# A change to a kernel

A Trainium2 kernel in Tile for eight cores. Each change is traced through the code before it is run; then its result is given, and at the end why.

## The inputs

From the reference program:

~~~python
D_MODEL = 1024
BATCH = 1
SEQ = 256
DEPTH = 2
N_Q_HEADS = 8
N_KV_HEADS = 2
GQA_GROUP = N_Q_HEADS // N_KV_HEADS
HEAD_DIM = 64
WINDOW = 128
WIN_BLOCK = 128
ROPE_THETA = 10000.0
MASK_VALUE = -1e30
HGRN_HEADS = 4
HGRN_KEY_DIM = 128
HGRN_VAL_DIM = 128
HGRN_CHUNK = 16
LOGF_MIN = -4.0
LB_FLOOR = 1e-30
N_GROUPS = 4
EXPERTS_PER_GROUP = 8
N_EXPERTS = N_GROUPS * EXPERTS_PER_GROUP
TOP_K = 2
D_EXPERT = 512
MOE_BLOCK = 128
NORM_EPS = 1e-6
ATTN_Q_W = N_Q_HEADS * HEAD_DIM
ATTN_KV_W = N_KV_HEADS * HEAD_DIM
HGRN_F_W = HGRN_HEADS * HGRN_KEY_DIM
HGRN_V_W = HGRN_HEADS * HGRN_VAL_DIM
SPLIT_SIZES = (ATTN_Q_W, ATTN_KV_W, ATTN_KV_W,
               HGRN_F_W, HGRN_F_W, HGRN_F_W, HGRN_V_W, HGRN_V_W,
               D_MODEL, D_MODEL)
IN_WIDTH = sum(SPLIT_SIZES)
kernel_name = "hybrid_swa_hgrn2_hmoe_encoder"
_drawn_inputs = setup_float32
def setup_float32(seed: int = 0) -> dict:
    key = jax.random.key(0)
    ks = jax.random.split(key, 18)
    f32 = jnp.float32
    nrm = lambda k, shape, scale: jax.random.normal(k, shape, f32) * scale
    return {
        "x": nrm(ks[0], (BATCH, SEQ, D_MODEL), 1.0),
        "attn_norm_g": 1.0 + nrm(ks[1], (DEPTH, D_MODEL), 0.02),
        "w_in": nrm(ks[2], (DEPTH, D_MODEL, IN_WIDTH), D_MODEL ** -0.5),
        "sink_logits": nrm(ks[3], (DEPTH, N_Q_HEADS), 0.5),
        "hgrn_lb_table": nrm(ks[4], (DEPTH, 2, HGRN_F_W), 0.5),
        "hgrn_norm_g": 1.0 + nrm(ks[5], (DEPTH, HGRN_V_W), 0.02),
        "w_up_attn": nrm(ks[6], (DEPTH, ATTN_Q_W, D_MODEL), ATTN_Q_W ** -0.5),
        "w_up_hgrn": nrm(ks[7], (DEPTH, HGRN_V_W, D_MODEL), HGRN_V_W ** -0.5),
        "w_out": nrm(ks[8], (DEPTH, D_MODEL, D_MODEL), D_MODEL ** -0.5),
        "ffn_norm_g": 1.0 + nrm(ks[9], (DEPTH, D_MODEL), 0.02),
        "w_router_group": nrm(ks[10], (DEPTH, D_MODEL, N_GROUPS), D_MODEL ** -0.5),
        "b_router_group": nrm(ks[11], (DEPTH, N_GROUPS), 0.01),
        "w_router_expert": nrm(ks[12], (DEPTH, N_GROUPS, D_MODEL, EXPERTS_PER_GROUP), D_MODEL ** -0.5),
        "b_router_expert": nrm(ks[13], (DEPTH, N_GROUPS, EXPERTS_PER_GROUP), 0.01),
        "w_expert_gate": nrm(ks[14], (DEPTH, N_EXPERTS, D_MODEL, D_EXPERT), D_MODEL ** -0.5),
        "w_expert_up": nrm(ks[15], (DEPTH, N_EXPERTS, D_MODEL, D_EXPERT), D_MODEL ** -0.5),
        "w_expert_down": nrm(ks[16], (DEPTH, N_EXPERTS, D_EXPERT, D_MODEL), D_EXPERT ** -0.5),
        "final_norm_g": 1.0 + nrm(ks[17], (D_MODEL,), 0.02),
    }
def setup_float32(seed=0):
    import zlib
    import numpy as np
    out = dict(_drawn_inputs(seed))
    spreads = {}
    factors = {'sink_logits': 8.0,
     'hgrn_norm_g': 3.063,
     'b_router_expert': 4.183,
     'final_norm_g': 8.206,
     'b_router_group': 2.853}
    for name, (base, spread) in spreads.items():
        noise = np.random.default_rng([zlib.crc32(name.encode()), seed]).standard_normal(out[name].shape)
        drawn = base * np.exp(spread * noise) if base else spread * noise
        out[name] = __import__('jax').numpy.asarray(drawn.astype(out[name].dtype))
    for name, factor in factors.items():
        out[name] = (out[name] * factor).astype(out[name].dtype)
    return out
def setup_inputs():
    return {k: jnp.asarray(v).astype(jnp.bfloat16) for k, v in setup_float32(0).items()}
~~~

## The kernel

This version passes the check below. Parts that the changes do not touch are left out, as marked.

~~~python
import contextlib
import numpy as np
from concourse import bass, mybir
AF = mybir.ActivationFunctionType
OP = mybir.AluOpType
AX = mybir.AxisListType
BF = mybir.dt.bfloat16
F32 = mybir.dt.float32
HF = mybir.dt.float16
U16 = mybir.dt.uint16
ALL = ("core_a", "core_b", "hbm")
GROUPS = [list(range(8))]
DEPTH = 2
CAP = 32
EPS = 1e-6
NEG = -1e30
def input_shard_spec():
    return {
        "sink_logits": (None, ALL),
        "hgrn_lb_table": (None, None, ("core_a", "core_b")),
        "hgrn_norm_g": (None, ALL),
        "w_up_attn": (None, None, ALL),
        "w_up_hgrn": (None, None, ALL),
        "w_out": (None, ALL, None),
        "w_expert_gate": (None, ALL, None, None),
        "w_expert_up": (None, ALL, None, None),
        "w_expert_down": (None, ALL, None, None),
    }
# ... lines 29 to 63 left out
def kernel(tc, ins, outs):
    nc = tc.nc
    V, S, PE, GP, SY = nc.vector, nc.scalar, nc.tensor, nc.gpsimd, nc.sync
# ... lines 67 to 69 left out
    with contextlib.ExitStack() as st:
        one = st.enter_context(tc.sbuf_pool(name="one", bufs=1))
# ... lines 72 to 75 left out
        def T(shape, dt, name):
            return one.tile(list(shape), dt, name=name)
        def L(shape, dt, name):
            return phase[0].tile(list(shape), dt, name=name)
        def PS(dt=F32):
            return psum.tile([128, 512 if dt == F32 else 1024], dt, name="ps")
        def sync_dep(later, earlier):
            tc.add_manual_dep(
                later.ins,
                earlier.ins.name,
                mybir.DependencyInfo(mybir.DependencyClass.Sync, mybir.DependencyReason.DATA),
                reason="order",
            )
        hot_ps = hot.tile([128, 512], F32, name="hot")
        def warm(n, after=None):
            for _ in range(n):
                m = PE.matmul(hot_ps[:, :], cst[:, 0:128], cst[:, 0:512], start=True, stop=True)
                if after is not None:
                    sync_dep(m, after)
        def shift(n, after):
            for _ in range(n):
                sync_dep(PE.matmul(hot_ps[0:1, 0:1], cst[0:1, 0:1], cst[0:1, 0:1], start=True, stop=True), after)
        chain = []
        def wdma(o, i, depth=4):
            d = SY.dma_start(out=o, in_=i)
            if len(chain) >= depth:
                tc.add_manual_dep(
                    d.ins,
                    chain[-depth].ins.name,
                    mybir.DependencyInfo(mybir.DependencyClass.Sync, mybir.DependencyReason.DATA),
                    reason="short weight queue",
                )
            chain.append(d)
# ... lines 109 to 116 left out
        def C(name):
            o, n = coff[name]
            return cst[:, o : o + n]
# ... lines 120 to 124 left out
        S.dma_start(out=small[0:8, :], in_=ins["attn_norm_g"][0].rearrange("(k p) -> k p", p=128))
        S.dma_start(out=small[8:12, :], in_=ins["hgrn_lb_table"].rearrange("l d p -> (l d) p"))
        S.dma_start(out=small[12:14, 64:128], in_=ins["hgrn_norm_g"][:, :])
# ... lines 128 to 153 left out
        def load_router(l):
            rg = T([128, 4, 2, 4], BF, "wrg")
            re = T([128, 4, 4, 2, 8], BF, "wre")
            wdma(
                rg[:].rearrange("p g c f -> p g (c f)"),
                ins["w_router_group"][l].rearrange("(g p c) f -> p g (c f)", g=4, c=2),
            )
            wdma(
                re[:].rearrange("p e g c f -> p (e g) (c f)"),
                ins["w_router_expert"][l].rearrange("e (g p c) f -> p (e g) (c f)", g=4, c=2),
            )
            rw.append((rg, re))
        def prep_router(l, after):
            rg, re = rw[l]
            rf = T([128, 4, 2, 36], F32, "wrf")
            sync_dep(S.copy(rf[:, :, :, 0:4], rg[:]), after)
            o = rf[:, :, :, 4:36].rearrange("p g c (e f) -> p (g c) e f", e=4)
            for e in range(4):
                sync_dep(S.copy(o[:, :, e, :], re[:, e].rearrange("p g c f -> p (g c) f")), after)
            wr.append(rf)
        def load_experts(l, kinds):
            for k in kinds:
                row = [wpool.tile([128, 4, 1024] if k == "down" else [128, 8, 512], BF, name="we") for _ in range(4)]
# ... lines 177 to 191 left out
        extras = [
            (sinkb[:], ins["sink_logits"].rearrange("l o -> o l").broadcast_to((128, 2))),
            (rows[:, 0, :], ins["attn_norm_g"][1].rearrange("(g f) -> g f", g=4)),
            (rows[:, 1:3, :], ins["ffn_norm_g"].rearrange("l (g f) -> g l f", g=4)),
            (rows[:, 3, :], ins["final_norm_g"].rearrange("(g f) -> g f", g=4)),
            (xb[:], ins["x"][0][bass.ds(pid * 32, 32), :].rearrange("t (g f) -> g t f", g=4)),
            (brow[:, :, 0:4], ins["b_router_group"][:, :].unsqueeze(0).broadcast_to((32, 2, 4))),
            (
                brow[:, :, 4:36],
                ins["b_router_expert"].rearrange("l g e -> l (g e)").unsqueeze(0).broadcast_to((32, 2, 32)),
            ),
        ]
        mhalf = T([128, 2], F32, "mhalf")
        V.memset(mhalf[:], -0.5)
        last_pow = [None]
        def rstd(src, n, cols, name, scale):
            v = L([n, cols], F32, name + "v")
            V.tensor_scalar(v[:], src, scale, EPS, OP.mult, OP.add)
            r = L([n, cols], F32, name + "r")
            last_pow[0] = GP.tensor_tensor(r[:], v[:], mhalf[0:n, 0:cols], OP.pow)
            return r
        junk = L([128, 8, 260], HF, "mya")[:].rearrange("p a b -> p (a b)")
        junk0, junk1 = junk[:, 0:1024], junk[:, 1024:2048]
        ss0 = L([128, 2], F32, "ss0")
        S.activation(junk0, xf[:, 0, :], AF.Square, accum_out=ss0[:, 0:1])
        V.scalar_tensor_tensor(junk1, xf[:, 1, :], 1.0, xf[:, 1, :], OP.mult, OP.mult, accum_out=ss0[:, 1:2])
        V.tensor_copy(identb[:], C("ident"))
        smallT = PS(BF)
        PE.transpose(smallT[:, 0:16], small[0:16, :], identb[0:16, 0:16])
        sc = T([128, 16], F32, "sc")
        V.tensor_copy(sc[:], smallT[:, 0:16])
        r0 = rstd(ss0[:], 128, 2, "n0", 1.0 / 1024)
        xn0 = L([128, 2, 1024], HF, "yrecv")
        warm(9)
        V.tensor_scalar(xn0[:, 0, :], xf[:, 0, :], r0[:, 0:1], None, OP.mult)
        V.tensor_scalar(xn0[:, 1, :], xf[:, 1, :], r0[:, 1:2], None, OP.mult)
        hT0 = L([128, 8, 256], HF, "mhT")
        for k4 in range(2):
            tp = PS(HF)
            for kk_ in range(4):
# ... lines 232 to 238 left out
            for kk_ in range(4):
                k = 4 * k4 + kk_
                if k % 2:
                    S.activation(hT0[:, k, :], tp[:, 256 * kk_ : 256 * kk_ + 256], AF.Copy, scale=sc[:, k : k + 1])
                else:
                    V.tensor_scalar(hT0[:, k, :], tp[:, 256 * kk_ : 256 * kk_ + 256], sc[:, k : k + 1], None, OP.mult)
        identf = T([128, 128], F32, "identf")
        sync_dep(GP.tensor_copy(identf[:], C("ident")), last_pow[0])
        samef = T([128, 128], F32, "samef")
        sync_dep(GP.tensor_copy(samef[:], C("same_tok")), last_pow[0])
        GP.tensor_scalar(ltm[:], C("ge"), -1.0, 1.0, OP.mult, OP.add)
        for a, n_ in enumerate(("ge", "le")):
            GP.tensor_scalar(bias_win[:, 128 * a : 128 * a + 128], C(n_), 1e30, -1e30, OP.mult, OP.add)
        ones1 = T([128, 1], F32, "ones1")
        GP.memset(ones1[:], 1.0)
        onesb = T([128, 128], HF, "onesb")
        GP.memset(onesb[:], 1.0)
        lbm = T([128, 2], F32, "lbm")
        V.tensor_tensor(lbm[:], sc[:, 8:10], sc[:, 10:12], OP.max)
        lbe = T([128, 4], F32, "lbe")
        V.tensor_tensor(lbe[:, 0:2], sc[:, 8:10], lbm[:], OP.subtract)
        V.tensor_tensor(lbe[:, 2:4], sc[:, 10:12], lbm[:], OP.subtract)
        S.activation(lbe[:], lbe[:], AF.Exp)
        lbs = T([128, 2], F32, "lbs")
        V.tensor_tensor(lbs[:], lbe[:, 0:2], lbe[:, 2:4], OP.add)
        V.reciprocal(lbs[:], lbs[:])
        lb = T([128, 2, 2], F32, "lb")
        V.memset(lb[:, 0, :], 0.0)
        V.tensor_tensor(lb[:, 1, :], lbe[:, 2:4], lbs[:], OP.mult)
        lbv = lb[:].rearrange("p a b -> p (a b)")
        fc = T([128, 4], F32, "fc")
        V.tensor_scalar(fc[:], lbv, -0.5, 0.5, OP.mult, OP.add)
        fa = T([128, 4], F32, "fa")
        V.tensor_scalar(fa[:], lbv, 1e-30, None, OP.max)
        V.tensor_tensor(fa[:], fa[:], fc[:], OP.add)
        e4 = float(np.exp(-4.0))
        fmin = T([128, 4], F32, "fmin")
        fci = T([128, 4], F32, "fci")
        V.tensor_scalar(fci[:], fc[:], 1e-30, None, OP.max)
        V.reciprocal(fci[:], fci[:])
        V.tensor_scalar(fmin[:], fa[:], -1.0, e4, OP.mult, OP.add)
        V.tensor_tensor(fmin[:], fmin[:], fci[:], OP.mult)
        ka = T([128, 4], F32, "ka")
        V.tensor_scalar(ka[:], fa[:], -0.5, 0.5, OP.mult, OP.add)
        kc = T([128, 4], F32, "kc")
        V.tensor_scalar(kc[:], fc[:], -0.5, None, OP.mult)
        gcol = T([128, 2], F32, "gcol")
        V.tensor_scalar(gcol[:], sc[:, 12:14], 0.5, None, OP.mult)
        kp = [[T([128, 4, 4, 32], BF, "kp%d%d" % (d, a)) for a in range(2)] for d in range(2)]
        for d in range(2):
            for a in range(2):
                GP.memset(kp[d][a][:], 0.0)
        at = [T([128, 2, 128], HF, "at%d" % d) for d in range(2)]
        for d in range(2):
            GP.memset(at[d][:], 0.0)
        xs = T([128, 2, 257], F32, "xs")
        GP.memset(xs[:, :, 0:1], 0.0)
        sinkf = T([128, 2], F32, "sinkf")
        gvec = T([128, 4, 256], BF, "gvec")
        gc = T([128, 2, 2, 4], F32, "gc")
        brf = T([32, 2, 36], F32, "brf")
        xr = T([128, 256], F32, "xr0")
        def late_constants(after):
            sync_dep(V.tensor_copy(xr[:], xb[:]), after)
            sync_dep(V.tensor_copy(brf[:], brow[:]), after)
            ps = PS()
            for l in range(2):
                for c in range(2):
                    o = 8 * l + 4 * c
                    PE.matmul(ps[:, o : o + 4], rows[:, 1 + l, c:256:2], identb[0:4, 0:4], start=True, stop=True)
            sync_dep(V.tensor_copy(gc[:].rearrange("p l c g -> p (l c g)"), ps[:, 0:16]), after)
            for i in range(4):
                ps = PS()
                PE.matmul(ps[:, 0:256], C("grp")[0:4, :], rows[:, i, :], start=True, stop=True)
                sync_dep(S.copy(gvec[:, i, :], ps[:, 0:256]), after)
        def norm_stat(x, name, hot_n=0):
            junk = L([128, 256], F32, "junk")
            ss = L([128, 1], F32, name + "ss")
            S.activation(junk[:], x[:], AF.Square, accum_out=ss[:])
            ps = PS()
            warm(hot_n, PE.matmul(ps[:, 0:1], samef[:], ss[:], start=True, stop=True))
            return rstd(ps[:, 0:1], 128, 1, name, 1.0 / 1024)
        def gather(dst, sends):
            with tc.collective(replica_groups=GROUPS, shared_outs=[dst], sems=1) as cc:
                (sem,) = cc.sems
                inc = 0
                for o, i, kw in sends:
                    inc += cc.remote_dma_broadcast_einops(o, i, remote_sem=sem, **kw)
                cc.wait_inc(sem, inc, acquire=[dst])
        def reduce_tokens(make, x_old, name, ys):
            yr = L([128, 2, 1024], HF, "yrecv")
            for a in range(2):
                for h in range(2):
                    o = ys[:, a, 512 * h : 512 * h + 512]
                    if h == 0:
                        sent = S.copy(o, make(a, h))
                    else:
                        V.tensor_copy(o, make(a, h))
            warm(10, sent)
            if name == "xr0":
                shift(16, sent)
            gather(yr[:], [(yr[:], ys[:], dict(rearrange="R (S p) a f -> S (R p) a f"))])
            acc = PS()
# ... lines 342 to 351 left out
            xn = T([128, 256], F32, name)
            sent = V.tensor_tensor(xn[:], acc[:, 0:256], x_old[:], OP.add)
            return xn
        def mixer(l, xr):
            tag = "m"
            w = win[l]
            if l == 0:
                def xk(k):
                    return hT0[:, k, :]
                def xt(k, a, j):
                    return hT0[:, k, 128 * a + 32 * j : 128 * a + 32 * j + 32]
            else:
                r = norm_stat(xr, tag, 4)
                hb = L([128, 256], HF, tag + "hb")
                V.scalar_tensor_tensor(hb[:], xr[:], r[:], gvec[:, 0, :], OP.mult, OP.mult)
                tp = PS(HF)
                for c in range(2):
                    PE.transpose(tp[:, 128 * c : 128 * c + 128], hb[:, 128 * c : 128 * c + 128], C("ident"))
                hs = L([128, 256], HF, tag + "hs")
                sent = V.tensor_copy(hs[:], tp[:, 0:256])
                warm(11, sent)
                shift(15, sent)
                hT = L([128, 8, 256], HF, tag + "hT")
                gather(hT[:], [(hT[:], hs[:], dict(repeat="R p f -> S p R f"))])
                hv = hT[:].rearrange("p r (c g q) -> p r c g q", c=2, g=4)
                def xk(k):
                    return hv[:, :, k % 2, k // 2, :]
                def xt(k, a, j):
                    return hv[:, 4 * a + j, k % 2, k // 2, :]
            def proj(dst, c0, n, tp=None):
                for k in range(8):
                    PE.matmul(dst, w[:, k, c0 : c0 + n], xk(k), start=(k == 0), stop=(k == 7), tile_position=tp)
            pz = PS()
            proj(pz[:, 0:256], 256, 128)
            proj(pz[:, 256:512], 384, 128)
            pq = PS()
            proj(pq[:, 0:256], 128, 128)
            pqk = PS()
            proj(pqk[:, 0:256], 0, 128)
            with tc.manual_schedule(engines={mybir.EngineType.Activation}):
                th = L([128, 2, 256], F32, tag + "th")
                S.activation(th[:].rearrange("p a b -> p (a b)"), pz[:, :], AF.Tanh, scale=0.5)
                lf = L([128, 2, 256], F32, tag + "lf")
                kk = L([128, 2, 256], HF, tag + "kk")
                for d in range(2):
                    i = 2 * l + d
                    V.tensor_scalar(th[:, d, :], th[:, d, :], fmin[:, i : i + 1], None, OP.max)
                    GP.tensor_scalar(kk[:, d, :], th[:, d, :], kc[:, i : i + 1], ka[:, i : i + 1], OP.mult, OP.add)
                for d in range(2):
                    i = 2 * l + d
                    S.activation(lf[:, d, :], th[:, d, :], AF.Ln, scale=fc[:, i : i + 1], bias=fa[:, i : i + 1])
                qc = L([128, 256], HF, tag + "qc")
                qs = L([128, 256], HF, tag + "qs")
                V.tensor_tensor(qc[:], pqk[:, 0:256], C("cos"), OP.mult)
                V.tensor_tensor(qs[:], pqk[:, 0:256], C("sin"), OP.mult)
                pr = PS()
                for i, n in enumerate(("q", "k")):
                    PE.matmul(pr[0:64, 256 * i : 256 * i + 256], C("sel_" + n), qc[:], start=True, stop=False)
                    PE.matmul(pr[0:64, 256 * i : 256 * i + 256], C("rot_" + n), qs[:], start=False, stop=True)
                pvi = PS()
                for a in range(2):
                    for k in range(8):
                        for j in range(4):
                            PE.matmul(
                                pvi[32 * j : 32 * j + 32, 128 * a : 128 * a + 128],
                                xt(k, a, j),
                                w[:, k, 512:640],
                                start=(k == 0),
                                stop=(k == 7),
                                tile_position=(0, 32 * j),
                            )
                pog = PS()
                proj(pog[64:128, 0:256], 640, 64, (0, 64))
                for d in range(2):
                    V.tensor_tensor_scan(
                        xs[:, d, 1:257], ones1[:].broadcast_to((128, 256)), lf[:, d, :], 0.0, OP.mult, OP.add
                    )
                tq = L([128, 256], F32, tag + "tq")
                S.activation(tq[:], pq[:, 0:256], AF.Tanh, scale=0.5)
                qh = L([128, 256], HF, tag + "qh")
                dd = L([128, 2, 256], F32, tag + "lf")
                ep = L([128, 2, 256], BF, tag + "ep")
                en = L([128, 2, 256], BF, tag + "en")
                du = L([128, 2, 16], F32, tag + "du")
                eu = L([128, 2, 16], F32, tag + "eu")
                for d in range(2):
                    src = xs[:, d, 1:257] if d == 0 else xs[:, d, 0:256]
                    mid = xs[:, d, 16:257].rearrange("p (i c) -> p i c", c=1)[:, ::32, :]
                    V.tensor_tensor(
                        dd[:, d, :].rearrange("p (i c) -> p i c", c=32),
                        src.rearrange("p (i c) -> p i c", c=32),
                        mid.broadcast_to((128, 8, 32)),
                        OP.subtract,
                    )
                GP.tensor_tensor(du[:], xs[:, :, 16:257:16], xs[:, :, 0:256:16], OP.subtract)
                V.scalar_tensor_tensor(qh[:], tq[:], 1.0, pq[:, 0:256], OP.add, OP.mult)
                for d in range(2):
                    S.activation(ep[:, d, :], dd[:, d, :], AF.Exp)
                    S.activation(en[:, d, :], dd[:, d, :], AF.Exp, scale=-1.0)
                S.activation(eu[:], du[:], AF.Exp)
                dx = L([128, 2, 2, 4, 4], F32, tag + "dx")
                dm = L([128, 2, 2, 4], F32, tag + "dm")
                for a in range(2):
                    b0 = 128 * a
                    mids = xs[:, 0, b0 + 16 : b0 + 128 : 32].unsqueeze(2).broadcast_to((128, 4, 4))
                    ends = xs[:, 0, b0 + 32 : b0 + 129 : 32].unsqueeze(1).broadcast_to((128, 4, 4))
                    GP.tensor_tensor(dx[:, 0, a], mids, ends, OP.subtract)
                    mids = xs[:, 1, b0 + 16 : b0 + 128 : 32].unsqueeze(2).broadcast_to((128, 4, 4))
                    beg = xs[:, 1, b0 : b0 + 128 : 32].unsqueeze(1).broadcast_to((128, 4, 4))
                    GP.tensor_tensor(dx[:, 1, a], beg, mids, OP.subtract)
                cen = xs[:, 0, 128:129].broadcast_to((128, 4))
                GP.tensor_tensor(dm[:, 0, 0], cen, xs[:, 0, 32:129:32], OP.subtract)
                GP.tensor_tensor(dm[:, 0, 1], xs[:, 0, 144:257:32], cen, OP.subtract)
                cen = xs[:, 1, 128:129].broadcast_to((128, 4))
                GP.tensor_tensor(dm[:, 1, 0], xs[:, 1, 128:256:32], cen, OP.subtract)
                GP.tensor_tensor(dm[:, 1, 1], cen, xs[:, 1, 16:128:32], OP.subtract)
                dxf = dx[:].rearrange("p d a i j -> p (d a i j)")
                V.tensor_scalar(dxf, dxf, 0.0, None, OP.min)
                ex = L([128, 2, 2, 4, 4], F32, tag + "ex")
                S.activation(ex[:].rearrange("p d a i j -> p (d a i j)"), dxf, AF.Exp)
                em = L([128, 2, 2, 4], F32, tag + "em")
                S.activation(
                    em[:].rearrange("p d a i -> p (d a i)"), dm[:].rearrange("p d a i -> p (d a i)"), AF.Exp
                )
                qk = L([64, 512], HF, tag + "qk")
# ... lines 477 to 486 left out
                    PE.matmul(
                        psc[:, 128 : 384][:, 128 * a : 128 * a + 128],
                        identb[:],
                        bias_win[:, 128 * a : 128 * a + 128],
                        start=False,
                        stop=True,
                    )
                vi = L([128, 2, 128], HF, tag + "vi")
                S.copy(vi[:].rearrange("p a b -> p (a b)"), pvi[:, 0:256])
                if l == 0:
                    S.copy(sinkf[:], sinkb[:])
                pg = PS()
                proj(pg[:, 0:256], 704, 128)
                proj(pg[:, 256:512], 832, 128)
                tog = L([128, 256], F32, tag + "tq")
                S.activation(tog[64:128, :], pog[64:128, 0:256], AF.Tanh, scale=0.5)
                sog = L([128, 256], F32, tag + "sog")
                V.scalar_tensor_tensor(sog[64:128, :], tog[64:128, :], 1.0, pog[64:128, 0:256], OP.add, OP.mult)
                mx = L([128, 2], F32, tag + "mx")
                sc3 = psc[:, :].rearrange("p (a s) -> p a s", a=2)
                V.reduce_max(mx[:], sc3, axis=AX.X)
                nm = L([128, 2], F32, tag + "nm")
                V.tensor_scalar(nm[:], mx[:], sinkf[:, l : l + 1], -1.0, OP.max, OP.mult)
                pf = L([128, 512], HF, tag + "pf")
                den = L([128, 2], F32, tag + "den")
                for a in range(2):
                    S.activation(
                        pf[:, 256 * a : 256 * a + 256],
                        sc3[:, a, :],
                        AF.Exp,
                        bias=nm[:, a : a + 1],
                        accum_out=den[:, a : a + 1],
                    )
                es = L([128, 2], F32, tag + "es")
                S.activation(es[:], nm[:], AF.Exp, bias=sinkf[:, l : l + 1])
                def c32(ap):
                    return ap.rearrange("p (i c) -> p i c", c=32)
                qm, kx, qx = [], [], []
                for d in range(2):
                    eq, ek = (ep, en) if d == 0 else (en, ep)
                    q_ = L([128, 256], BF, tag + "qm%d" % d)
                    km = L([128, 256], BF, tag + "km%d" % d)
                    V.tensor_tensor(km[:], kk[:, d, :], ek[:, d, :], OP.mult)
                    V.tensor_tensor(q_[:], qh[:], eq[:, d, :], OP.mult)
                    for a in range(2):
                        diag = kp[d][a][:].rearrange("p i j c -> p (i j) c")[:, 0:16:5, :]
                        GP.tensor_copy(diag, c32(km[:, 128 * a : 128 * a + 128]))
                    ke = L([128, 256], BF, tag + "ke%d" % d)
                    sel = eu[:, d, 1:16:2] if d == 0 else eu[:, d, 0:16:2]
                    V.tensor_tensor(c32(ke[:]), c32(km[:]), sel.unsqueeze(2).broadcast_to((128, 8, 32)), OP.mult)
                    for a in range(2):
                        for i in range(4):
                            j0, j1 = (0, i) if d == 0 else (i + 1, 4)
                            if j1 <= j0:
                                continue
                            V.tensor_tensor(
                                kp[d][a][:, i, j0:j1, :],
                                c32(ke[:, 128 * a + 32 * j0 : 128 * a + 32 * j1]),
                                ex[:, d, a, i, j0:j1].unsqueeze(2).broadcast_to((128, j1 - j0, 32)),
                                OP.mult,
                            )
                    ks, qsx = (0, 1) if d == 0 else (1, 0)
                    kx_ = L([128, 128], BF, tag + "kx%d" % d)
                    GP.tensor_tensor(
                        c32(kx_[:]),
                        c32(ke[:, 128 * ks : 128 * ks + 128]),
                        em[:, d, 0].unsqueeze(2).broadcast_to((128, 4, 32)),
                        OP.mult,
                    )
                    qx_ = L([128, 128], BF, tag + "qx%d" % d)
                    GP.tensor_tensor(
                        c32(qx_[:]),
                        c32(q_[:, 128 * qsx : 128 * qsx + 128]),
                        em[:, d, 1].unsqueeze(2).broadcast_to((128, 4, 32)),
                        OP.mult,
                    )
# ... lines 563 to 566 left out
                for d in range(2):
# ... lines 568 to 578 left out
                    PE.matmul(pa[:, 256:384], kx[d][:], qx[d][:], start=True, stop=True)
                    m = C("le" if d == 0 else "ge").bitcast(U16)
                    V.copy_predicated(
                        at[d][:], m.unsqueeze(1).broadcast_to((128, 2, 128)), pa[:, 0:256].rearrange("p (a t) -> p a t", a=2)
                    )
                    S.copy(ao[:, d, :], pa[:, 256:384])
                V.tensor_tensor(den[:], den[:], es[:], OP.add)
                V.reciprocal(den[:], den[:])
                pn = L([128, 512], HF, tag + "pn")
                for a in range(2):
                    S.activation(
                        pn[:, 256 * a : 256 * a + 256], pf[:, 256 * a : 256 * a + 256], AF.Copy, scale=den[:, a : a + 1]
                    )
                po = PS()
# ... lines 593 to 614 left out
                    )
                yp = L([128, 260], HF, tag + "yp")
                S.copy(yp[0:64, 0:256], pya[0:64, 0:256])
                V.scalar_tensor_tensor(
                    yp[64:128, 0:256], po[64:128, 0:256], gcol[64:128, l : l + 1], sog[64:128, :], OP.mult, OP.mult
                )
                pss = PS()
                for a in range(2):
                    PE.matmul(
                        pss[:, a : a + 1], o2[64:128, 128 * a : 128 * a + 128], onesb[64:128, 0:1], start=True, stop=True
                    )
                sq = yp[:, 256:260].bitcast(BF)
                V.tensor_copy(sq[:, 0:2], pss[:, 0:2])
                sent = V.tensor_tensor(sq[:, 2:4], pss[:, 0:2], sq[:, 0:2], OP.subtract)
                tg = L([128, 2, 256], F32, tag + "th")[:].rearrange("p a b -> p (a b)")
                S.activation(tg, pg[:, :], AF.Tanh, scale=0.5)
                sg = L([128, 2, 256], F32, tag + "sg")[:].rearrange("p a b -> p (a b)")
                GP.tensor_scalar(sg, tg, 0.5, 0.5, OP.mult, OP.add)
            ya = L([128, 8, 260], HF, tag + "ya")
            gather(ya[:], [(ya[:], yp[:], dict(repeat="R p f -> S p R f"))])
            if l == 0:
                late_constants(sent)
            prep_router(l, sent)
            warm(8 - l, sent)
            shift(15 * l, sent)
            ssr = L([128, 2], F32, tag + "ssr")
            V.reduce_sum(ssr[:], ya[:, :, 256:260].bitcast(BF).rearrange("p r (h a) -> p a r h", h=2), axis=AX.XY)
            rs = rstd(ssr[:], 128, 2, tag + "h", 1.0 / 512)
            pua, puh = PS(), PS()
            for r_ in range(8):
                PE.matmul(pua[:, 0:256], wup[l][0:64, r_, :], ya[0:64, r_, 0:256], start=(r_ == 0), stop=(r_ == 7))
                PE.matmul(
                    puh[:, 0:256],
# ... lines 648 to 653 left out
            for a in range(2):
                PE.matmul(
                    prs[:, 128 * a : 128 * a + 128],
                    rs[:, a : a + 1].broadcast_to((128, 128)),
                    identf[:],
                    start=True,
# ... lines 660 to 664 left out
            for a in range(2):
                def half(ap):
                    return ap.rearrange("p (s a q) -> p s a q", s=8, a=2)[:, :, a, :]
                o = mg[:, 128 * a : 128 * a + 128].rearrange("p (s q) -> p s q", s=8)
                V.tensor_tensor(half(m1[:]), half(pua[:, 0:256]), half(sg[:, 0:256]), OP.mult)
                V.tensor_tensor(half(m2[:]), half(puh[:, 0:256]), half(sg[:, 256:512]), OP.mult)
                V.tensor_tensor(half(m2[:]), half(m2[:]), half(prs[:, 0:256]), OP.mult)
                V.tensor_tensor(o, half(m1[:]), half(m2[:]), OP.add)
            def make(a, h):
                ps = PS()
                PE.matmul(
                    ps[:, :], mg[:, 128 * a : 128 * a + 128], wout[l][:, 512 * h : 512 * h + 512], start=True, stop=True
                )
                return ps[:, :]
            return reduce_tokens(make, xr, "xr1", L([128, 2, 1024], HF, "ysend"))
        def moe(l, xr):
# ... lines 681 to 685 left out
            V.tensor_tensor(
                hT[:].rearrange("p (k q) -> p k q", k=8),
                tp[:, 0:256].rearrange("p (k q) -> p k q", k=8),
                gc[:, l].rearrange("p c g -> p (c g)").unsqueeze(2).broadcast_to((128, 8, 32)),
                OP.mult,
            )
# ... lines 692 to 698 left out
            lg = L([32, 36], F32, tag + "lg")
            sent = V.scalar_tensor_tensor(lg[:], plg[0:32, 0:36], r[0:32, :], brf[:, l, :], OP.mult, OP.add)
            V.scalar_tensor_tensor(hb[:], xr[:], r[:], gvec[:, 1 + l, :], OP.mult, OP.mult)
            warm(8, sent)
            big = L([32, 4], F32, tag + "big")
            V.tensor_scalar(big[:], lg[:, 0:4], float(2.0**100), None, OP.mult)
# ... lines 705 to 707 left out
            V.scalar_tensor_tensor(
                le[:],
                big[:].unsqueeze(2).broadcast_to((32, 4, 8)),
                gm[:],
                lg[:, 4:36].rearrange("p (g e) -> p g e", g=4),
                OP.subtract,
                OP.add,
            )
            lef = le[:].rearrange("p g e -> p (g e)")
            t8 = L([32, 8], F32, tag + "t8")
            V.max(t8[:], lef)
            e2 = L([32, 1], F32, tag + "e2")
            S.activation(e2[:], t8[:, 0:1], AF.Exp, scale=-1.0, bias=t8[:, 1:2])
            ngm = L([32, 1], F32, tag + "ngm")
            V.tensor_scalar(ngm[:], gm[:], -float(2.0**-100), None, OP.mult)
            ge = L([32, 4], F32, tag + "ge")
            pt = L([32, 1], F32, tag + "pt")
            S.activation(ge[:], lg[:, 0:4], AF.Exp, bias=ngm[:], accum_out=pt[:])
            m1 = L([32, 32], F32, tag + "m1")
            V.tensor_scalar(m1[:], lef, t8[:, 0:1], None, OP.is_equal)
            den = L([32, 1], F32, tag + "den")
            V.scalar_tensor_tensor(den[:], e2[:], 1.0, pt[:], OP.add, OP.mult)
            m2 = L([32, 32], F32, tag + "m2")
            V.tensor_scalar(m2[:], lef, t8[:, 1:2], e2[:], OP.is_equal, OP.mult)
            V.reciprocal(den[:], den[:])
            V.tensor_tensor(m1[:], m1[:], m2[:], OP.add)
            r1 = L([32, 32], F32, tag + "r1")
            sent = V.tensor_scalar(r1[:], m1[:], den[:], None, OP.mult)
            warm(5, sent)
            rm = L([128, 2, 4], F32, tag + "rm")
            with tc.collective(replica_groups=GROUPS, shared_outs=[hall[:], rm[:]], sems=2) as cc:
                inc = 0
                for g in range(4):
                    inc += cc.remote_dma_broadcast_einops(
                        hall[:, :, g, :],
                        hb[32 * g : 32 * g + 32, :],
                        remote_sem=cc.sems[0],
                        repeat="R (a p) f -> S (R p) a f",
                        sizes=dict(a=2),
                    )
                inc1 = cc.remote_dma_broadcast_einops(
                    rm[:], r1[:], remote_sem=cc.sems[1], rearrange="R (a p) (S e) -> S (R p) a e", sizes=dict(a=2)
                )
                cc.wait_inc(cc.sems[0], inc, acquire=[hall[:]])
                cc.wait_inc(cc.sems[1], inc1, acquire=[rm[:]])
            mk = L([128, 2, 4], HF, tag + "mk")
            sent = V.tensor_scalar(mk[:], rm[:], 0.0, None, OP.is_gt)
            cnt = PS()
            for a in range(2):
# ... lines 757 to 764 left out
            V.scalar_tensor_tensor(
                qp[:], pps[:, 0:8], 1.0, mk[:].rearrange("p a e -> p (a e)"), OP.add, OP.mult
            )
            hall2 = hall[:].rearrange("p a g f -> p a (g f)")
# ... lines 769 to 771 left out
            ys = L([128, 2, 1024], HF, "ysend")
            GP.memset(ys[:], 0.0)
            def columns(ps, x_, ws, n, c0, fill=(0, 0, 0, 0)):
                for k in range(n):
# ... lines 776 to 786 left out
            def slots(q, n):
                oh = L([128, 2, 128], HF, "oh" + n)
                def pairs(t):
                    return t[:].rearrange("p a (e c) -> p (a e) c", e=4)
                V.tensor_tensor(
                    pairs(oh),
                    q.unsqueeze(2).broadcast_to((128, 8, CAP)),
                    C("iota1").unsqueeze(1).broadcast_to((128, 8, CAP)),
                    OP.is_equal,
                )
                ohw = L([128, 2, 128], HF, "ohw" + n)
                V.tensor_tensor(
                    pairs(ohw),
                    pairs(oh),
                    rm[:].rearrange("p a e -> p (a e)").unsqueeze(2).broadcast_to((128, 8, CAP)),
                    OP.mult,
                )
                return oh, ohw
            def pick(oh, ohw, n):
                xg = L([128, 8, 128], HF, "xg" + n)
                for k4 in range(2):
                    pg = PS()
                    for k in range(4):
                        c0 = 512 * k4 + 128 * k
                        for a in range(2):
                            PE.matmul(
                                pg[:, 128 * k : 128 * k + 128],
                                hall2[:, a, c0 : c0 + 128],
                                oh[:, a, :],
# ... lines 816 to 819 left out
                    if k4 == 0:
                        S.copy(o, pg[:, :])
                    else:
                        V.tensor_copy(o, pg[:, :])
                pw = PS(HF)
                for a in range(2):
# ... lines 826 to 829 left out
            def gate(xg, pgt):
                columns(pgt, xg, we[l, "gate"], 8, 0)
                return pgt
            def ffn(xg, pgt, fill=(0, 0, 0, 0)):
                pup = PS()
                tg = L([128, 512], F32, "etg")
                S.activation(tg[:], pgt[:, :], AF.Tanh, scale=0.5)
                sg = L([128, 512], F32, "esg")
                V.scalar_tensor_tensor(sg[:], tg[:], 1.0, pgt[:, :], OP.add, OP.mult)
                columns(pup, xg, we[l, "up"], 8, 0)
                hh = L([128, 512], HF, "ehh")
                hhT = L([128, 4, 128], HF, "ehhT")
                for f2 in range(2):
                    c = slice(256 * f2, 256 * f2 + 256)
                    V.scalar_tensor_tensor(hh[:, c], sg[:, c], 0.5, pup[:, c], OP.mult, OP.mult)
                    pt_ = PS(HF)
                    for f in range(2):
# ... lines 847 to 853 left out
                for h in range(2):
                    py = PS()
                    columns(py, hhT, we[l, "down"], 4, 512 * h, fill if h == 0 else (0, 0, 0, 0))
                    for q_ in range(2):
                        c = slice(256 * q_, 256 * q_ + 256)
                        o = yy[:, 512 * h + 256 * q_ : 512 * h + 256 * q_ + 256]
                        if q_ == 0:
                            S.copy(o, py[:, c])
                        else:
                            V.tensor_copy(o, py[:, c])
                return yy
            def give(wtT, yy, more, a, h):
                ps = PS()
                c = slice(512 * h, 512 * h + 512)
                if more is not None:
                    PE.matmul(ps[:, :], C("ident"), more[:, a, c], start=True, stop=False)
                PE.matmul(ps[:, :], wtT[:, a, :], yy[:, c], start=(more is None), stop=True)
                return ps[:, :]
# ... lines 872 to 920 left out
~~~

## The check

Each version is built for the chip and then run in the instruction-level simulator with its race detector on. The run must end, and the outputs must be finite and agree with the reference within bounds. A version can fail by a data race, a semaphore race, a deadlock, NaN or inf, wrong values, a read of memory that it has not written, or a refusal by the build. The simulator fills memory that was never written with NaN and refuses most reads of bytes that still belong to an earlier tile. Tile gives a tile its slot at its first write; tiles of one tag take their slots in the order in which the code first writes them, while other ready work may be reordered; a deadlock over slots is found when the kernel is built. The race detector takes semaphore waits and drains, with what follows from them, as order. Queue order serves between TensorE's matmuls and transposes, except in the row-tile case below; on another engine it does not order a compute instruction's write after an earlier compute instruction's read, whatever the distance. It also counts as data races, when nothing orders them, two engines on one PSUM bank and 32-partition quadrant, reads included; two matmuls from different row tiles of one tiling mode into one bank and quadrant; and two Pool instructions in which different Q7 cores both read or both write the same 16 partitions, the cores being counted from each operand's start partition. A wait on an engine's compute instruction covers its earlier compute instructions. Most reads of SBUF or PSUM bytes last written under another tensor's name are refused, padding included.

## Change 1, to the kernel above

~~~diff
--- before.py
+++ after.py
@@ -213,6 +213,7 @@
         junk = L([128, 8, 260], HF, "mya")[:].rearrange("p a b -> p (a b)")
         junk0, junk1 = junk[:, 0:1024], junk[:, 1024:2048]
         ss0 = L([128, 2], F32, "ss0")
+        S.preload_act_table_set("natural_log_exp_and_others")
         S.activation(junk0, xf[:, 0, :], AF.Square, accum_out=ss0[:, 0:1])
         V.scalar_tensor_tensor(junk1, xf[:, 1, :], 1.0, xf[:, 1, :], OP.mult, OP.mult, accum_out=ss0[:, 1:2])
         V.tensor_copy(identb[:], C("ident"))
@@ -266,24 +267,17 @@
         V.memset(lb[:, 0, :], 0.0)
         V.tensor_tensor(lb[:, 1, :], lbe[:, 2:4], lbs[:], OP.mult)
         lbv = lb[:].rearrange("p a b -> p (a b)")
-        fc = T([128, 4], F32, "fc")
-        V.tensor_scalar(fc[:], lbv, -0.5, 0.5, OP.mult, OP.add)
-        fa = T([128, 4], F32, "fa")
-        V.tensor_scalar(fa[:], lbv, 1e-30, None, OP.max)
-        V.tensor_tensor(fa[:], fa[:], fc[:], OP.add)
+        kb = T([128, 4], F32, "kb")
+        V.tensor_scalar(kb[:], lbv, -1.0, 1.0, OP.mult, OP.add)
+        kn = T([128, 4], F32, "kn")
+        V.tensor_scalar(kn[:], lbv, -1.0, None, OP.add)
         e4 = float(np.exp(-4.0))
-        fmin = T([128, 4], F32, "fmin")
-        fci = T([128, 4], F32, "fci")
-        V.tensor_scalar(fci[:], fc[:], 1e-30, None, OP.max)
-        V.reciprocal(fci[:], fci[:])
-        V.tensor_scalar(fmin[:], fa[:], -1.0, e4, OP.mult, OP.add)
-        V.tensor_tensor(fmin[:], fmin[:], fci[:], OP.mult)
-        ka = T([128, 4], F32, "ka")
-        V.tensor_scalar(ka[:], fa[:], -0.5, 0.5, OP.mult, OP.add)
-        kc = T([128, 4], F32, "kc")
-        V.tensor_scalar(kc[:], fc[:], -0.5, None, OP.mult)
+        emax = T([128, 4], F32, "emax")
+        V.tensor_scalar(emax[:], lbv, -1.0, e4, OP.mult, OP.add)
+        V.tensor_scalar(emax[:], emax[:], 1e-8, 1.0 / (1.0 - e4), OP.max, OP.mult)
+        V.reciprocal(emax[:], emax[:])
         gcol = T([128, 2], F32, "gcol")
-        V.tensor_scalar(gcol[:], sc[:, 12:14], 0.5, None, OP.mult)
+        V.tensor_copy(gcol[:], sc[:, 12:14])
         kp = [[T([128, 4, 4, 32], BF, "kp%d%d" % (d, a)) for a in range(2)] for d in range(2)]
         for d in range(2):
             for a in range(2):
@@ -369,6 +363,7 @@
                     PE.transpose(tp[:, 128 * c : 128 * c + 128], hb[:, 128 * c : 128 * c + 128], C("ident"))
                 hs = L([128, 256], HF, tag + "hs")
                 sent = V.tensor_copy(hs[:], tp[:, 0:256])
+                sync_dep(S.preload_act_table_set("natural_log_exp_and_others"), sent)
                 warm(11, sent)
                 shift(15, sent)
                 hT = L([128, 8, 256], HF, tag + "hT")
@@ -390,16 +385,25 @@
             proj(pqk[:, 0:256], 0, 128)
             with tc.manual_schedule(engines={mybir.EngineType.Activation}):
                 th = L([128, 2, 256], F32, tag + "th")
-                S.activation(th[:].rearrange("p a b -> p (a b)"), pz[:, :], AF.Tanh, scale=0.5)
+                S.activation(th[:].rearrange("p a b -> p (a b)"), pz[:, :], AF.Exp, scale=-1.0)
                 lf = L([128, 2, 256], F32, tag + "lf")
                 kk = L([128, 2, 256], HF, tag + "kk")
+                sk = L([128, 2, 256], F32, tag + "sk")
+                tq = L([128, 256], F32, tag + "tq")
                 for d in range(2):
                     i = 2 * l + d
-                    V.tensor_scalar(th[:, d, :], th[:, d, :], fmin[:, i : i + 1], None, OP.max)
-                    GP.tensor_scalar(kk[:, d, :], th[:, d, :], kc[:, i : i + 1], ka[:, i : i + 1], OP.mult, OP.add)
+                    V.tensor_scalar(th[:, d, :], th[:, d, :], emax[:, i : i + 1], None, OP.min)
                 for d in range(2):
                     i = 2 * l + d
-                    S.activation(lf[:, d, :], th[:, d, :], AF.Ln, scale=fc[:, i : i + 1], bias=fa[:, i : i + 1])
+                    S.activation(lf[:, d, :], th[:, d, :], AF.Ln, bias=1.0)
+                    if d == 0:
+                        S.activation(tq[:], pq[:, 0:256], AF.Exp, scale=-1.0)
+                        GP.tensor_scalar(tq[:], tq[:], 1e30, 1.0, OP.min, OP.add)
+                    if l > 0:
+                        S.activation(th[:, d, :], th[:, d, :], AF.Ln, scale=lbv[:, i : i + 1], bias=1.0)
+                S.activation(
+                    sk[:].rearrange("p a b -> p (a b)"), lf[:].rearrange("p a b -> p (a b)"), AF.Exp, scale=-1.0
+                )
                 qc = L([128, 256], HF, tag + "qc")
                 qs = L([128, 256], HF, tag + "qs")
                 V.tensor_tensor(qc[:], pqk[:, 0:256], C("cos"), OP.mult)
@@ -423,11 +427,16 @@
                 pog = PS()
                 proj(pog[64:128, 0:256], 640, 64, (0, 64))
                 for d in range(2):
-                    V.tensor_tensor_scan(
-                        xs[:, d, 1:257], ones1[:].broadcast_to((128, 256)), lf[:, d, :], 0.0, OP.mult, OP.add
-                    )
-                tq = L([128, 256], F32, tag + "tq")
-                S.activation(tq[:], pq[:, 0:256], AF.Tanh, scale=0.5)
+                    if l == 0:
+                        V.tensor_tensor_scan(
+                            xs[:, d, 1:257], ones1[:].broadcast_to((128, 256)), lf[:, d, :], 0.0, OP.mult, OP.subtract
+                        )
+                    else:
+                        V.tensor_tensor_scan(xs[:, d, 1:257], th[:, d, :], lf[:, d, :], 0.0, OP.add, OP.subtract)
+                V.reciprocal(tq[:], tq[:])
+                for d in range(2):
+                    i = 2 * l + d
+                    GP.tensor_scalar(kk[:, d, :], sk[:, d, :], kn[:, i : i + 1], kb[:, i : i + 1], OP.mult, OP.add)
                 qh = L([128, 256], HF, tag + "qh")
                 dd = L([128, 2, 256], F32, tag + "lf")
                 ep = L([128, 2, 256], BF, tag + "ep")
@@ -444,7 +453,7 @@
                         OP.subtract,
                     )
                 GP.tensor_tensor(du[:], xs[:, :, 16:257:16], xs[:, :, 0:256:16], OP.subtract)
-                V.scalar_tensor_tensor(qh[:], tq[:], 1.0, pq[:, 0:256], OP.add, OP.mult)
+                V.tensor_tensor(qh[:], pq[:, 0:256], tq[:], OP.mult)
                 for d in range(2):
                     S.activation(ep[:, d, :], dd[:, d, :], AF.Exp)
                     S.activation(en[:, d, :], dd[:, d, :], AF.Exp, scale=-1.0)
@@ -499,9 +508,12 @@
                 proj(pg[:, 0:256], 704, 128)
                 proj(pg[:, 256:512], 832, 128)
                 tog = L([128, 256], F32, tag + "tq")
-                S.activation(tog[64:128, :], pog[64:128, 0:256], AF.Tanh, scale=0.5)
+                S.activation(tog[64:128, :], pog[64:128, 0:256], AF.Exp, scale=-1.0)
                 sog = L([128, 256], F32, tag + "sog")
-                V.scalar_tensor_tensor(sog[64:128, :], tog[64:128, :], 1.0, pog[64:128, 0:256], OP.add, OP.mult)
+                GP.tensor_scalar(tog[64:128, :], tog[64:128, :], 1e30, None, OP.min)
+                S.activation(tog[64:128, :], tog[64:128, :], AF.Ln, bias=1.0)
+                S.activation(tog[64:128, :], tog[64:128, :], AF.Exp, scale=-1.0)
+                V.tensor_tensor(sog[64:128, :], pog[64:128, 0:256], tog[64:128, :], OP.mult)
                 mx = L([128, 2], F32, tag + "mx")
                 sc3 = psc[:, :].rearrange("p (a s) -> p a s", a=2)
                 V.reduce_max(mx[:], sc3, axis=AX.X)
@@ -627,9 +639,11 @@
                 V.tensor_copy(sq[:, 0:2], pss[:, 0:2])
                 sent = V.tensor_tensor(sq[:, 2:4], pss[:, 0:2], sq[:, 0:2], OP.subtract)
                 tg = L([128, 2, 256], F32, tag + "th")[:].rearrange("p a b -> p (a b)")
-                S.activation(tg, pg[:, :], AF.Tanh, scale=0.5)
+                S.activation(tg, pg[:, :], AF.Exp, scale=-1.0)
                 sg = L([128, 2, 256], F32, tag + "sg")[:].rearrange("p a b -> p (a b)")
-                GP.tensor_scalar(sg, tg, 0.5, 0.5, OP.mult, OP.add)
+                GP.tensor_scalar(tg, tg, 1e30, None, OP.min)
+                S.activation(tg, tg, AF.Ln, bias=1.0)
+                S.activation(sg, tg, AF.Exp, scale=-1.0)
             ya = L([128, 8, 260], HF, tag + "ya")
             gather(ya[:], [(ya[:], yp[:], dict(repeat="R p f -> S p R f"))])
             if l == 0:
@@ -733,6 +747,7 @@
             V.tensor_tensor(m1[:], m1[:], m2[:], OP.add)
             r1 = L([32, 32], F32, tag + "r1")
             sent = V.tensor_scalar(r1[:], m1[:], den[:], None, OP.mult)
+            sync_dep(S.preload_act_table_set("exp_and_others"), sent)
             warm(5, sent)
             rm = L([128, 2, 4], F32, tag + "rm")
             with tc.collective(replica_groups=GROUPS, shared_outs=[hall[:], rm[:]], sems=2) as cc:
~~~

### Trace

1. The diff, in order.
 - Prologue: ACT table preload before the first Square.
 - Constants: `fc`, `fa`, `fmin`, `fci`, `ka`, `kc` go; `kb`, `kn`, `emax` (each [128,4] F32) come; `gcol` loses its factor 0.5.
 - Layer 1 entry: a preload ordered after `sent`.
 - Gate block: `th` becomes exp(-z); new `sk` [128,2,256] F32; `tq` moves up; `lf` becomes ln(1+e).
 - Scan: `OP.subtract`, and for l=1 `th` as first input; `kk` is written later, from `sk`.
 - `qh`: a plain product with a reciprocal.
 - Output gate: `tog[64:128]` through Exp, Pool min, Ln, Exp; `sog` is a product.
 - Merge gate: `tg`, `sg` through Exp, Pool min, Ln, Exp.
 - MoE: a preload of `exp_and_others`.

2. Table sets. `natural_log_exp_and_others` holds both exp and ln, and Square and Copy are cheap filler in every set (the Trainium skill, "ScalarE: Activation LUTs"). The MoE uses Tanh and Exp, both in `exp_and_others`. The value returned by `preload_act_table_set` goes into `sync_dep`, which needs `.ins`; the page does not show that method's body, so this remains a small build risk.

3. Is the forget gate still the same function? Before: f = lb + (1-lb)·sigmoid(z). With e = exp(-z), f = (1+lb·e)/(1+e), so ln f = ln(1+lb·e) - ln(1+e). At l=1, `th` becomes `AF.Ln, scale=lbv[:, i:i+1], bias=1.0` and `lf` is ln(1+e). The scan is `th + state - lf`. At l=0 lb is 0 (`V.memset(lb[:, 0, :], 0.0)`), and `1*state - lf` suffices. Columns: i = 0,1 for l=0 and 2,3 for l=1, matching `lbv`. Values agree.

4. The clamp. f ≥ e4 means e ≤ (1-e4)/(e4-lb). `emax` = 1/(max(e4-lb, 1e-8)/(1-e4)), about 53.6 for lb=0 and about 1e8 where lb ≥ e4. `OP.min` also removes an infinite exp before Ln. No NaN arises.

5. Do the scale factors still cancel? Before, `qh` was 2·silu(q) and `kk` was 0.5·(1-f). Now `qh` is silu(q) and `kk = kn*sk + kb` = (1-lb)(1-s) = 1-f. The product is unchanged. `sog` was 2·silu with `gcol` halved; now silu with the whole `gcol`. `sg` was 0.5·tanh+0.5 and is now exp(-ln(1+e)). All agree. F is not supported.

6. Slots. `dd` takes tag "mlf" after `lf`. Readers of `lf` are the two scans and the `sk` Exp, which ACT runs before any Exp that reads `dd`. `tog` takes "mtq" after `tq`, whose last reader is `qh`. `tg` takes "mth" after `th`, last read by a scan at l=1. Each later writer waits only on earlier work, and ACT's order is the written one. No cycle appears. `sk` adds 2 KiB per partition to the phase pool; the pool total cannot be formed.

7. First write before first read. `kb`, `kn` and `emax` are written in the prologue; `sk` by one Exp over all 512 columns; `tq` by Exp, then Pool, then reciprocal. Only [64:128] of `tog` and `sog` is written, and only that is read in the printed lines. The removed constants have no printed reader left; lines 477 to 486 and 563 to 566 are left out, with no reason there for a name such as `fmin`. G does not follow.

8. New Pool instructions. `GP.tensor_scalar(tq[:]...)`, the `kk` pair and `GP.tensor_scalar(tg, ...)` start at partition 0 on 128 partitions: core k takes 16k to 16k+15, as every printed Pool instruction does. `GP.tensor_scalar(tog[64:128, :], ..., 1e30, None, OP.min)` starts at 64. By the check's counting, core 0 takes 64–79, core 1 80–95, core 2 96–111, core 3 112–127. In a 128-partition instruction those belong to cores 4 to 7. Operands are SBUF, so the engine is legal, but each pairing with another Pool instruction must be ordered by waits. The Trainium skill, "GPSIMD Engine Reference", warns that consecutive Pool instructions are no barrier between cores.

9. Which Pool neighbours are ordered before it? The min waits on ACT's `tog` Exp. ACT's earlier `em` Exp waits on the last `dm` subtraction, and that wait covers earlier Pool work such as `kk`, `du` and `dx`, if issued earlier. Those are closed by `em`.

10. Which later neighbours? `GP.tensor_copy(diag, c32(km[...]))` reads `km` and writes `kp`, on all 128 partitions. It waits for VectorE's `km` product, which needs only `kk` and `en`/`ep`. Does the copy wait for the min? It does if VectorE runs `V.tensor_tensor(sog[64:128, :], ...)` ahead of `km`: `sog` waits for the last `tog` Exp, which waits through Ln for the min. That is the written order, but the `manual_schedule` names only Activation. VectorE's order is free.

11. Test by readiness. ACT's order is ep/en for both d, `eu`, `ex`, `em`, the left-out lines, `vi` copy, at l=0 the `sinkf` copy, then `tog` Exp. `km` for d=0 is ready once its `en` and `kk` are done, several ACT instructions before `tog` Exp begins. `sog` is ready only after Exp, a Pool pass, Ln and Exp more. VectorE therefore has `km` ready well ahead of `sog`, and the scheduler may take it first. Then the diagonal copies take no data from anything that follows the min. If they are queued before the min, the min takes its input from ACT's `tog` Exp, which does not depend on `km` or the copies. If queued after it, their wait on `km` does not cover the min.

12. In either queue order, core 0 (min) and core 4 (copy) both read and both write partitions 64–79, likely with no wait between. The byte ranges differ (`tog` against `km`/`kp`). The check counts exactly this as a data race. The later `kx_` and `qx_` Pool products need the same ordering.

13. Remaining places. The closing `tg` min is on 128 partitions with aligned cores. The Exp of `pog` and `sog`'s read of it touch one bank from ACT and VectorE, but the dependency through `tog` orders them. `pq` is likewise ordered: Exp, Pool, reciprocal, then `qh`.

14. Weighing. The algebra, lifetimes and table sets hold. The one fault followed to an end is the Pool instruction at start partition 64 beside 128-partition Pool copies. It depends on VectorE taking `km` before `sog`, which readiness makes likely. The forecast is a data race on Pool; if VectorE keeps the written order, the change would pass.

Verdict before the run: it fails with a data race (chance of passing: 32 in 100).

### Result

The version passed the check.

## Why change 1 passed

A near version was refused by the build:

~~~text
AssertionError: tensor_scalar on nc.gpsimd: op0=add and op1=pow must each be one of bypass, add, subtract, mult, max, min, is_equal, is_gt, is_ge, is_le, is_lt, the Pool engine's TENSOR_SCALAR op set (neuron-cc: NCC_IXCG966 "Instruction engine check failed (Pool)"; a bit-vector op pair is a Vector-engine-only form there, NCC_IBIR766). not_equal and the bit-vector ops run on nc.vector.tensor_scalar; divide, pow, mod and abs_max on neither engine's tensor_scalar
~~~

From that version to this one:

~~~diff
--- before.py
+++ after.py
@@ -390,4 +390,5 @@
                 kk = L([128, 2, 256], HF, tag + "kk")
                 sk = L([128, 2, 256], F32, tag + "sk")
+                tq = L([128, 256], F32, tag + "tq")
                 for d in range(2):
                     i = 2 * l + d
@@ -396,4 +397,7 @@
                     i = 2 * l + d
                     S.activation(lf[:, d, :], th[:, d, :], AF.Ln, bias=1.0)
+                    if d == 0:
+                        S.activation(tq[:], pq[:, 0:256], AF.Exp, scale=-1.0)
+                        GP.tensor_scalar(tq[:], tq[:], 1e30, 1.0, OP.min, OP.add)
                     if l > 0:
                         S.activation(th[:, d, :], th[:, d, :], AF.Ln, scale=lbv[:, i : i + 1], bias=1.0)
@@ -430,7 +434,5 @@
                     else:
                         V.tensor_tensor_scan(xs[:, d, 1:257], th[:, d, :], lf[:, d, :], 0.0, OP.add, OP.subtract)
-                tq = L([128, 256], F32, tag + "tq")
-                S.activation(tq[:], pq[:, 0:256], AF.Exp, scale=-1.0)
-                GP.tensor_scalar(tq[:], tq[:], 1.0, -1.0, OP.add, OP.pow)
+                V.reciprocal(tq[:], tq[:])
                 for d in range(2):
                     i = 2 * l + d
@@ -509,5 +511,7 @@
                 S.activation(tog[64:128, :], pog[64:128, 0:256], AF.Exp, scale=-1.0)
                 sog = L([128, 256], F32, tag + "sog")
-                GP.tensor_scalar(tog[64:128, :], tog[64:128, :], 1.0, -1.0, OP.add, OP.pow)
+                GP.tensor_scalar(tog[64:128, :], tog[64:128, :], 1e30, None, OP.min)
+                S.activation(tog[64:128, :], tog[64:128, :], AF.Ln, bias=1.0)
+                S.activation(tog[64:128, :], tog[64:128, :], AF.Exp, scale=-1.0)
                 V.tensor_tensor(sog[64:128, :], pog[64:128, 0:256], tog[64:128, :], OP.mult)
                 mx = L([128, 2], F32, tag + "mx")
@@ -638,5 +642,7 @@
                 S.activation(tg, pg[:, :], AF.Exp, scale=-1.0)
                 sg = L([128, 2, 256], F32, tag + "sg")[:].rearrange("p a b -> p (a b)")
-                GP.tensor_scalar(sg, tg, 1.0, -1.0, OP.add, OP.pow)
+                GP.tensor_scalar(tg, tg, 1e30, None, OP.min)
+                S.activation(tg, tg, AF.Ln, bias=1.0)
+                S.activation(sg, tg, AF.Exp, scale=-1.0)
             ya = L([128, 8, 260], HF, tag + "ya")
             gather(ya[:], [(ya[:], yp[:], dict(repeat="R p f -> S p R f"))])
~~~

The place where this could most easily have broken is the Pool clamp on half the partitions, `GP.tensor_scalar(tog[64:128, :], tog[64:128, :], 1e30, None, OP.min)`. It is legal: one op, `OP.min`, on SBUF operands. It takes its input from the ACT Exp of `pog`, and the ACT Ln on `tog[64:128, :]` waits for it. No race was reported with the 128-partition Pool instructions near it. Which waits order each pair is not shown.

The near version formed 1/(1+e) on Pool with `OP.add, OP.pow` at three places: `tq`, `tog` and `sg`. The message names op0=add and op1=pow and lists Pool's `tensor_scalar` op set, which holds min, add and mult but no pow. That list is the deciding rule, and it comes from the message. The passing version uses `OP.min, OP.add` and `V.reciprocal(tq[:], tq[:])` for `tq`, and min, then Ln with bias 1.0, then Exp with scale -1.0 for the other two. `OP.pow` remains in `GP.tensor_tensor(r[:], v[:], mhalf[0:n, 0:cols], OP.pow)`, a `tensor_tensor`, to which the message's list does not apply.

On a chip. No chip run of this version is shown, and a pass in the simulator leaves that open.

The trace in hindsight. Steps 11 and 12 went wrong. Step 11 assumed VectorE "may take" `km` before `sog`, and step 12 turned that possibility into "no wait between". No schedule was derived, though the written order places `sog` ahead of `km`, and in that order the ACT Exp, VectorE product and copy form a chain of waits from the clamp to the Pool copies. Step 10 had found this chain.

Step 9 stands: its condition "if issued earlier" is met in the written order, where Pool's `kk`, `du` and `dx` instructions come before the last `dm` subtraction that `em` waits for. Step 2 goes past its source: the page it names lists relu, copy, identity and abs as filler in every set, not Square, so Square's place in `natural_log_exp_and_others` is not shown.

Step 8 checked memory for the new Pool operand but not its ops. The near version's fault lies there: the pairs `OP.min, OP.add`, `OP.mult, OP.add` and a lone `OP.min` should have been tested against Pool's op set. The race named in step 12 was not reported in the passing version; whether another schedule would show it is not run. The algebra in steps 3 to 5 stands.

To carry over. When a change moves arithmetic onto Pool's `tensor_scalar`, check each op against that instruction's own set, and where the operand starts at partition 64, do not claim a race from a possible reordering alone.
